# A change to a kernel

A Trainium2 kernel in Tile. Each change is traced through the code before it is run; then its result is given, and at the end why.

## The inputs

From the reference program:

~~~python
D_MODEL = 1024
BATCH = 1
SEQ = 256
DEPTH = 1
SSD_EXPAND = 2
D_INNER = SSD_EXPAND * D_MODEL
SSD_HEAD_DIM = 64
SSD_HEADS = D_INNER // SSD_HEAD_DIM
SSD_GROUPS = 8
SSD_STATE = 128
SSD_CONV = 5
SSD_CHUNK = 128
CONV_DIM = D_INNER + 2 * SSD_GROUPS * SSD_STATE
ATTN_HEAD_DIM = 64
ATTN_Q_HEADS = D_MODEL // ATTN_HEAD_DIM
ATTN_KV_HEADS = 4
ATTN_WIDTH = ATTN_Q_HEADS * ATTN_HEAD_DIM
KV_WIDTH = ATTN_KV_HEADS * ATTN_HEAD_DIM
WINDOW = 128
BLOCK = 128
N_BUCKETS = 32
MAX_DISTANCE = 128
D_FF = 4 * D_MODEL
EPS = 1e-6
IN_SPLITS = (D_INNER, CONV_DIM, 2 * SSD_HEADS, ATTN_WIDTH, KV_WIDTH, KV_WIDTH, 2 * D_MODEL)
N_IN = sum(IN_SPLITS)
GRID_W = 64
N_HEADS = 8
HEAD_DIM = 64
ATTN_WIDTH_2 = N_HEADS * HEAD_DIM
CONV_WIDTH = D_MODEL // 2
CONV_K = 3
WIN_ROWS_MAX = 8
WIN_COLS = 16
Q_COL_BLOCK = 16
KEY_COL_SPAN = 32
D_FF_2 = 4 * D_MODEL
NEG_INF = -1e30
PROJ_SPLITS = [ATTN_WIDTH_2, ATTN_WIDTH_2, ATTN_WIDTH_2, CONV_WIDTH, CONV_WIDTH, CONV_WIDTH, D_MODEL]
def setup_inputs(seed=0):
    out = dict(first_inputs(seed))
    for name, value in second_inputs(seed + 1).items():
        if name != "x":
            out[name + "_2"] = value
    return out
def setup_inputs(seed=0):
    import zlib
    import numpy as np
    out = dict(_drawn_inputs(seed))
    spreads = {}
    factors = {'attn_sink': 8.0,
     'norm1_g_2': 4.884,
     'q_norm_g_2': 64.0,
     'k_norm_g_2': 64.0,
     'norm2_g_2': 35.408,
     'rpb_2': 8.0}
    for name, (base, spread) in spreads.items():
        noise = np.random.default_rng([zlib.crc32(name.encode()), seed]).standard_normal(out[name].shape)
        drawn = base * np.exp(spread * noise) if base else spread * noise
        out[name] = __import__('jax').numpy.asarray(drawn.astype(out[name].dtype))
    for name, factor in factors.items():
        out[name] = (out[name] * factor).astype(out[name].dtype)
    return out
~~~

## The kernel

This version passes the check below. Parts that the changes do not touch are left out, as marked.

~~~python
import math
from contextlib import ExitStack
import numpy as np
import concourse.bass as bass
import concourse.tile as tile
from concourse import mybir
from concourse._compat import with_exitstack
F32 = mybir.dt.float32
F32R = mybir.dt.float32r
AF = mybir.ActivationFunctionType
ALU = mybir.AluOpType
AX = mybir.AxisListType
PSUM = bass.MemoryType.PSUM
DRAM = bass.MemoryType.DRAM
P = 128
T = 256
D = 1024
EPS = 1e-6
NEG = -1e30
def shape_constants():
    c = {}
    s = np.arange(P)
# ... lines 23 to 46 left out
def block_kernel(ctx: ExitStack, tc: tile.TileContext, a: dict):
    nc = tc.nc
    act, dve, pool, pe, sync = nc.scalar, nc.vector, nc.gpsimd, nc.tensor, nc.sync
    dbg = a.get("dbg", {})
    def dump(name, ap):
        if name in dbg:
            sync.dma_start(out=dbg[name], in_=ap)
    const = ctx.enter_context(tc.tile_pool(name="const", bufs=1))
    res = ctx.enter_context(tc.tile_pool(name="res", bufs=1))
    tiny = ctx.enter_context(tc.tile_pool(name="tiny", bufs=2))
    dram = ctx.enter_context(tc.tile_pool(name="dram", bufs=1, space=DRAM))
    pmm = ctx.enter_context(tc.tile_pool(name="pmm", bufs=3, space=PSUM))
    psm = ctx.enter_context(tc.tile_pool(name="psm", bufs=5, space=PSUM))
    NW, NX, NF = 6, 2, 8
    wp = ctx.enter_context(tc.tile_pool(name="wp", bufs=NW))
    def bank(tag="sm"):
        if tag == "mm":
            t = pmm.tile([P, 512], F32, tag="mm", name="mm")
        else:
            t = psm.tile([P, 512], F32, tag="sm", name="sm")
        return t
    def pair(name, nt, pl, tag=None):
        hi = pl.tile([P, nt, T], F32R, name=name + "_h", tag=(tag or name) + "_h")
        lo = pl.tile([P, nt, T], F32R, name=name + "_l", tag=(tag or name) + "_l")
        return hi, lo
    def halves_of(out, x, scale=None):
        hi, lo = out
        if scale is None:
            act.activation(out=hi, in_=x, func=AF.Copy)
            dve.tensor_tensor(out=lo, in0=x, in1=hi.bitcast(F32), op=ALU.subtract)
        else:
            act.activation(out=hi, in_=x, func=AF.Copy, scale=scale)
            dve.scalar_tensor_tensor(out=lo, in0=x, scalar=scale, in1=hi.bitcast(F32), op0=ALU.mult, op1=ALU.subtract)
    w_in, w_2 = a["w_in"][0], a["w_in_2"][0]
    S3 = slice(None)
    units = []
    for_half = []
    def unit(name, srcs, shape, cut, where="w"):
        units.append(dict(name=name, srcs=srcs, shape=shape, cut=cut, where=where))
    def rows(w, k0, nk, c0, ncol):
        return w[k0 * P:(k0 + nk) * P, c0:c0 + ncol].rearrange("(k p) n -> p k n", p=P)
    def cols_unit(name, w, c0, where="w"):
        unit(name, [((S3,), rows(w, 0, 8, c0, 256))], [8, 256], 1, where)
    def q_unit(m, jp, where):
        c0 = 6208 + 512 * m + 128 * jp
        unit("q%d%d" % (m, jp), [((S3, S3, hf), rows(w_in, 0, 8, c0 + 256 * hf, 128)) for hf in range(2)],
             [8, 2, 128], 2, where)
    def chunk_units(name, w, c0, where="w"):
        for u in range(2):
            unit("%s%d" % (name, u), [((S3,), rows(w, 4 * u, 4, c0, 512))], [4, 512], 0, where)
    HELD = 3
    def row_units(name, w, nk):
        for u in range(nk // 2):
            unit("%s%d" % (name, u), [((S3,), rows(w, 2 * u, 2, 0, D))], [2, D], 0, "f" if u >= nk // 2 - HELD else "w")
# ... lines 101 to 120 left out
    for u in range(4):
        unit("ao%d" % u, [((slice(64 * i, 64 * i + 64), slice(4 * m, 4 * m + 4)), wa[i, m][:, :, 256 * u:256 * u + 256])
                          for i in range(2) for m in range(2)], [8, 256], 1)
    row_units("wo", a["w_o"][0], 8)
    def mlp_units(name, w1, w2):
        chunk_units(name + "c", w1, 0)
        unit(name + "d", [((S3,), rows(w1, 0, 8, 512, 256))], [8, 256], 0)
        for u in range(3, 16):
            cols_unit("%si%d" % (name, u), w1, 256 * u)
        row_units(name + "o", w2, 32)
# ... lines 131 to 135 left out
    for u in range(2):
        for n, c in (("cc", 2048), ("ch", 2560), ("cb", 1536)):
            cols_unit("%s%d" % (n, u), w_2, c + 256 * u)
    for n, c in (("ga2", 3072), ("gb2", 4096)):
# ... lines 140 to 150 left out
    def load():
        u = units[state["loaded"]]
        raw = wp.tile([P, *u["shape"]], F32, tag="raw", name="raw_" + u["name"], bufs=3)
        for ix, ap in u["srcs"]:
            sync.dma_start(out=raw[ix], in_=ap)
        raws[state["loaded"]] = raw
        state["loaded"] += 1
    def split():
        j = state["split"]
        if j >= 2 * len(units):
            return False
        u = units[j // 2]
        where = u["where"]
        if where == "x":
            where = "x" if free["x"] else "w"
        if not free[where] or (u["where"] == "x" and not pools.get("x")):
            return False
        free[where] -= 1
        while state["loaded"] <= j // 2:
            load()
        raw = raws[j // 2]
        n = u["shape"][u["cut"]] // 2
        ix = [S3] * (len(u["shape"]) + 1)
        ix[u["cut"] + 1] = slice((j % 2) * n, (j % 2 + 1) * n)
        s2 = list(u["shape"])
        s2[u["cut"]] = n
        nm = "%s_%d" % (u["name"], j % 2)
        pl, th, tl, nb = {"w": (wp, "whi", "wlo", NW), "x": (pools.get("x"), "xhi", "xlo", NX),
                          "f": (pools.get("f"), "fh", "fl", NF)}[where]
        hi = pl.tile([P, *s2], F32R, tag=th, name="wh_" + nm, bufs=nb)
        lo = pl.tile([P, *s2], F32R, tag=tl, name="wl_" + nm, bufs=nb)
# ... lines 182 to 188 left out
        state["split"] += 1
        return True
    def take(name):
        j = state["used"]
        assert units[j // 2]["name"] == name, (units[j // 2]["name"], name)
        while state["split"] <= j:
            assert split(), name
        for _ in range(2):
            if not split():
                break
        state["used"] += 1
        return ready.pop(j), owner[j]
    def done(*hs):
        for _, where in hs:
            free[where] += 1
    side = []
    def tick():
        for s in list(side):
            try:
                next(s)
            except StopIteration:
                side.remove(s)
    def drain():
        while side:
            tick()
    def feat(ps, w, xT, k0, nk, first, last, sl=None):
        wh, wl = w
        xh, xl = xT
        for k in range(nk):
            lh = wh[:, k] if sl is None else wh[:, k, sl]
            ll = wl[:, k] if sl is None else wl[:, k, sl]
            f = first and k == 0
            e = last and k == nk - 1
            pe.matmul(ps, lh, xh[:, k0 + k, :], start=f, stop=False)
            pe.matmul(ps, lh, xl[:, k0 + k, :], start=False, stop=False)
            pe.matmul(ps, ll, xh[:, k0 + k, :], start=False, stop=e)
    def tok(ps, w, xT, t, k0, nk, first, last):
        wh, wl = w
        xh, xl = xT
        q = slice(t * P, (t + 1) * P)
        for k in range(nk):
            f = first and k == 0
            e = last and k == nk - 1
            pe.matmul(ps, xh[:, k0 + k, q], wh[:, k], start=f, stop=False)
            pe.matmul(ps, xl[:, k0 + k, q], wh[:, k], start=False, stop=False)
            pe.matmul(ps, xh[:, k0 + k, q], wl[:, k], start=False, stop=e)
    def flat(w):
        return tuple(e.rearrange("p k o n -> p k (o n)") if len(e.shape) == 4 else e for e in w)
    def product(name, xT, post=None):
        ps = bank("mm")
        for i in range(2):
            h = take(name)
            feat(ps[:, i * T:(i + 1) * T], flat(h[0]), xT, 0, 8, True, True)
            done(h)
            if post:
                post(ps, i)
            tick()
        return ps
    def tok_product(name, xT):
        ps = bank("mm")
        hs = [take(name), take(name)]
        for t in range(2):
            for i in range(2):
                tok(ps[:, t * T:(t + 1) * T], hs[i][0], xT, t, 4 * i, 4, i == 0, i == 1)
            if t:
                done(*hs)
            tick()
        return ps
    xin = a["x"].rearrange("b (t p) d -> p (b t) d", p=P)
    c1 = ctx.enter_context(ExitStack())
    yp = c1.enter_context(tc.tile_pool(name="yp", bufs=1))
    yF = yp.tile([P, 16, T], F32, name="yF")
    q = yp.tile([P, 8, T], F32, name="q")
    k = yp.tile([P, 2, T], F32, name="k")
    v = yp.tile([P, 2, T], F32, name="v")
    c2 = c1.enter_context(ExitStack())
    cq = c2.enter_context(tc.tile_pool(name="cq", bufs=1))
    pools["x"] = c2.enter_context(tc.tile_pool(name="wx", bufs=NX))
    free["x"] = NX
    c0 = c2.enter_context(ExitStack())
    sp0 = c0.enter_context(tc.tile_pool(name="sp0", bufs=1))
    half = const.tile([P, 4], F32, name="half")
    pool.memset(half, -0.5)
    ones = const.tile([P, P], F32, name="ones")
    pool.memset(ones, 1.0)
    vr = sp0.tile([P, 2, P], F32, name="vr")
    pool.memset(vr[:, 1, :], 0.0)
    g_row = sp0.tile([1, D], F32, name="g_row")
    ident = const.tile([P, P], F32, name="ident")
    x0 = [sp0.tile([P, D], F32, name="x0%d" % t) for t in range(2)]
    sync.dma_start(out=g_row, in_=a["pre_mix_norm"])
    sync.dma_start(out=x0[0], in_=xin[:, 0, :])
    sync.dma_start(out=ident, in_=a["c_ident"])
    sync.dma_start(out=x0[1], in_=xin[:, 1, :])
    load()
    vr2 = a["conv_w"][0].rearrange("k o (t p) -> (k o t) p", p=P)
    sync.dma_start(out=vr[:, 0, :], in_=vr2[0:128])
    sync.dma_start(out=vr[0:32, 1, :], in_=vr2[128:160])
    sync.dma_start(out=vr[32:64, 1, :], in_=a["conv_b"][0].rearrange("(t p) -> t p", p=P))
    sync.dma_start(out=vr[64:80, 1, :], in_=a["b_gate"][0].rearrange("(t p) -> t p", p=P))
    sync.dma_start(out=vr[80:96, 1, :], in_=a["ssd_norm"][0].rearrange("(t p) -> t p", p=P))
    sync.dma_start(out=vr[96:108, 1, :], in_=a["conv_w_2"][0].rearrange("k (t p) -> (k t) p", p=P))
    dt_raw = cq.tile([P, 8, 64], F32, name="dt_raw")
    sync.dma_start(out=dt_raw, in_=rows(w_in, 0, 8, 6144, 64))
    load()
    tri = const.tile([P, 2, P], F32, name="tri")
    sync.dma_start(out=tri, in_=a["c_tri"])
    def bcast(name, ap, n, pl=const, tag=None, eng=sync):
        t = pl.tile([P, n], F32, name=name, tag=tag or name)
        eng.dma_start(out=t, in_=ap.rearrange("(o n) -> o n", o=1).broadcast_to([P, n]))
        return t
    def gain(name, pl):
        return bcast("g_" + name, a[name][0], D, pl, "gain")
    alog = bcast("alog", a["a_log"][0].rearrange("r h -> (r h)"), 64, eng=sync)
    dskip = bcast("dskip", a["d_skip"][0], 32, eng=sync)
    sink = bcast("sink", a["attn_sink"][0], 16, eng=sync)
    dtb = const.tile([64, 1], F32, name="dtb")
    sync.dma_start(out=dtb, in_=a["dt_bias"][0].rearrange("r (h o) -> (r h) o", o=1))
    def rstd(ss, n, width, name):
        ms = tiny.tile([P, n], F32, tag="ms%d" % n, name="ms_" + name)
        dve.tensor_scalar(out=ms, in0=ss, scalar1=1.0 / width, scalar2=EPS, op0=ALU.mult, op1=ALU.add)
        r = tiny.tile([P, n], F32, tag="rs%d" % n, name="rs_" + name)
        pool.tensor_tensor(out=r, in0=ms, in1=half[:, 0:1].broadcast_to([P, n]) if n > 4 else half[:, 0:n], op=ALU.pow)
        return r
    HC = [slice(0, 512), slice(512, 1024)]
    def norm(src, t, g, name, pl):
        ss = tiny.tile([P, 1], F32, tag="ss", name="ss_%s%d" % (name, t))
        h = pl.tile([P, D], F32, tag="hn", name="hn_%s%d" % (name, t), bufs=2)
        act.activation(out=h, in_=src, func=AF.Square, accum_out=ss)
        r = rstd(ss, 1, D, "%s%d" % (name, t))
        for n, c in enumerate(HC):
            dve.scalar_tensor_tensor(out=h[:, c], in0=src[:, c], scalar=r[:, 0:1], in1=g[n], op0=ALU.mult, op1=ALU.mult)
        return h
    def transposes(src, dst, t):
        for h in range(2):
            ps = bank()
            for j in range(4):
                kk = 4 * h + j
                pe.transpose(ps[:, j * P:(j + 1) * P], src[:, kk * P:(kk + 1) * P], ident)
            o = (S3, slice(4 * h, 4 * h + 4), slice(t * P, (t + 1) * P))
            halves_of((dst[0][o], dst[1][o]), ps.rearrange("p (j t) -> p j t", j=4))
    hT = pair("hT", 8, res, "xT")
    gp = []
    for n, c in enumerate(HC):
        ps = bank("mm")
        pe.matmul(ps, ones[0:1, :], g_row[:, c], start=True, stop=True)
        gp.append(ps)
    for t in range(2):
        h = norm(x0[t], t, gp, "a", sp0)
        transposes(h, hT, t)
    vecs = const.tile([P, 2 * P], F32, name="vecs")
    ps = bank()
    for j in range(2):
        pe.transpose(ps[:, j * P:(j + 1) * P], vr[:, j, :], ident)
    act.activation(out=vecs, in_=ps[:, 0:2 * P], func=AF.Copy)
    c0.close()
    s2 = c2.enter_context(tc.tile_pool(name="s2", bufs=1))
    def conv_w(kk, t):
        return vecs[:, kk * 32 + t:kk * 32 + t + 1]
    def conv_b(t):
        return vecs[:, 160 + t:161 + t]
    def ssd_norm(t):
        return vecs[:, 208 + t:209 + t]
    def conv_w2(kk, t):
        return vecs[:, 224 + 4 * kk + t:225 + 4 * kk + t]
    bgh = const.tile([P, 16], F32, name="bgh")
    dve.tensor_scalar(out=bgh, in0=vecs[:, 192:208], scalar1=0.5, scalar2=None, op0=ALU.mult)
    bvd = dram.tile([16, 512], F32, name="bvd")
    def distances():
        tab = const.tile([32, 16], F32, name="tab")
        sync.dma_start(out=tab, in_=a["rel_bias_table"])
        oneh = yp.tile([P, 512], F32, name="oneh", tag="sg", bufs=8)[0:32]
        sync.dma_start(out=oneh, in_=a["c_onehot"])
        band = yp.tile([P, 512], F32, name="band", tag="sg", bufs=8)[0:16]
        sync.dma_start(out=band, in_=a["c_band"])
        yield
        yield
        yield
        ps = bank()
        pe.matmul(ps[0:16, :], tab, oneh, start=True, stop=True)
        dve.tensor_tensor(out=band, in0=ps[0:16, :], in1=band, op=ALU.add)
        sync.dma_start(out=bvd, in_=band)
    def gates(name, f0):
        sg = yp.tile([P, 2, T], F32, tag="sg", name=name, bufs=8)
        def post(ps, i):
            act.activation(out=sg[:, i, :], in_=ps[:, i * T:(i + 1) * T], func=AF.Tanh, bias=bgh[:, f0 + i:f0 + i + 1],
                           scale=0.5)
        product(name, hT, post)
        return sg
    def q_product(m, jp):
        f = 4 * m + 2 * jp
        def post(ps, i):
            act.activation(out=q[:, f + i, :].rearrange("p (b t) -> p b t", b=2),
                           in_=ps[:, i * T:(i + 1) * T].rearrange("p (b t) -> p b t", b=2)[:, :, ::-1],
                           func=AF.Copy, scale=0.125)
        product("q%d%d" % (m, jp), hT, post)
    dt = cq.tile([P, 2, 64], F32, name="dt")
    cs = cq.tile([P, 2, 64], F32, name="cs")
    ve = cq.tile([P, 2, 64], F32, name="ve")
    us = cq.tile([P, 2, 32], F32, name="us")
    csd = dram.tile([64, T], F32, name="csd")
    def step_sizes():
        dth = cq.tile([P, 8, 64], F32R, name="dt_h")
        dtl = cq.tile([P, 8, 64], F32R, name="dt_l")
        halves_of((dth, dtl), dt_raw)
        ps = bank()
        feat(ps[0:64, 0:T], (dth, dtl), hT, 0, 8, True, True)
        dtT = cq.tile([64, T], F32, name="dtT")
        act.activation(out=dtT, in_=ps[0:64, 0:T], func=AF.Identity, bias=dtb[:, 0:1])
        act.activation(out=alog, in_=alog, func=AF.Exp)
        yield
        ps = bank()
        for t in range(2):
            pe.transpose(ps[:, t * 64:(t + 1) * 64], dtT[:, t * P:(t + 1) * P], ident[0:64, 0:64])
        vv = ps[:, 0:P]
        e = cq.tile([P, P], F32, name="sp_e")
        act.activation(out=e, in_=vv, func=AF.Abs)
        act.activation(out=e, in_=e, func=AF.Exp, scale=-1.0)
        m = cq.tile([P, P], F32, name="sp_m")
        dve.tensor_scalar(out=m, in0=vv, scalar1=0.0, scalar2=None, op0=ALU.max)
        z = cq.tile([P, P], F32, name="sp_z")
        dve.tensor_scalar(out=z, in0=e, scalar1=2.0, scalar2=None, op0=ALU.add)
        dve.reciprocal(out=z, in_=z)
        dve.tensor_tensor(out=z, in0=z, in1=e, op=ALU.mult)
        w = cq.tile([P, P], F32, name="sp_w")
        dve.tensor_tensor(out=w, in0=z, in1=z, op=ALU.mult)
        qq = cq.tile([P, P], F32, name="sp_q")
        dve.tensor_scalar(out=qq, in0=w, scalar1=1.0 / 15, scalar2=None, op0=ALU.mult)
        for n in (13, 11, 9, 7, 5, 3):
            dve.scalar_tensor_tensor(out=qq, in0=qq, scalar=1.0 / n, in1=w, op0=ALU.add, op1=ALU.mult)
        dve.scalar_tensor_tensor(out=qq, in0=qq, scalar=1.0, in1=z, op0=ALU.add, op1=ALU.mult)
        dve.scalar_tensor_tensor(out=dt.rearrange("p t h -> p (t h)"), in0=qq, scalar=2.0, in1=m,
                                 op0=ALU.mult, op1=ALU.add)
        dump("dt", dt)
        av = cq.tile([P, 2, 64], F32, name="av")
        dve.scalar_tensor_tensor(out=av, in0=dt, scalar=-1.0,
                                 in1=alog[:, None, :].broadcast_to([P, 2, 64]),
                                 op0=ALU.mult, op1=ALU.mult)
        yield
        yield
        yield
        pr = bank()
        for t in range(2):
            pe.matmul(pr[0:64, t * T:(t + 1) * T], av[:, t, :], tri.rearrange("p r l -> p (r l)"),
                      start=True, stop=True)
        csT = cq.tile([64, T], F32, name="csT")
        prv = pr.rearrange("p (t r l) -> p t r l", t=2, r=2)
        csTv = csT.rearrange("p (t l) -> p t l", t=2)
        act.activation(out=csTv[0:32], in_=prv[0:32, :, 0, :], func=AF.Copy, scale=-1.0)
        act.activation(out=csTv[32:64], in_=prv[32:64, :, 1, :], func=AF.Copy, scale=-1.0)
        sync.dma_start(out=csd, in_=csT)
        pc = bank()
        for r in range(2):
            for t in range(2):
                o = t * 64 + r * 32
                pe.matmul(pc[:, o:o + 32], tri[:, r, :], av[:, t, r * 32:(r + 1) * 32], start=True, stop=True)
        pe.matmul(pc[:, 128:256], ones, av.rearrange("p t h -> p (t h)"), start=True, stop=True)
        act.activation(out=cs.rearrange("p t h -> p (t h)"), in_=pc[:, 0:128], func=AF.Copy)
        ue = cq.tile([P, 2, 64], F32, name="ue")
        act.activation(out=ue, in_=cs, func=AF.Exp)
        dve.tensor_tensor(out=ve.rearrange("p t h -> p (t h)"), in0=pc[:, 128:256],
                          in1=cs.rearrange("p t h -> p (t h)"), op=ALU.subtract)
        act.activation(out=ve, in_=ve, func=AF.Exp)
        pool.tensor_copy(out=us[:, 0, :], in_=ue[:, 0, 32:64])
        pool.tensor_copy(out=us[:, 1, :], in_=ue[:, 1, 0:32])
        dump("cs", cs)
        csbs.append(load_cs(0))
    def load_cs(g):
        csb = s2.tile([P, 2, 4, T], F32, tag="csb", name="csb%d" % g)
        for r in range(2):
            h0 = r * 32 + 4 * g
            sync.dma_start(out=csb[:, r], in_=csd[h0:h0 + 4, :].rearrange("(o h) l -> o h l", o=1)
                           .broadcast_to([P, 4, T]))
        return csb
    csbs, gts = [], []
    def conv(ps, i, f, acc):
        pv = ps[:, i * T:(i + 1) * T]
        act.activation(out=acc, in_=pv, func=AF.Identity, bias=conv_b(f), scale=conv_w(2, f))
        for kk, o in ((0, -2), (1, -1), (3, 1), (4, 2)):
            a0, a1 = max(0, -o), T - max(0, o)
            dve.scalar_tensor_tensor(out=acc[:, a0:a1], in0=pv[:, a0 + o:a1 + o], scalar=conv_w(kk, f),
                                     in1=acc[:, a0:a1], op0=ALU.mult, op1=ALU.add)
    def decays(g):
        csb = csbs.pop()
        gt = s2.tile([P, 2, 2, 4, P], F32, tag="gt", name="gt%d" % g)
        gts.append(gt)
        for c in range(2):
            for r in range(2):
                for h in range(4):
                    col = r * 32 + 4 * g + h
                    act.activation(out=gt[:, c, r, h, :], in_=csb[:, r, h, c * P:(c + 1) * P], func=AF.Relu,
                                   bias=cs[:, c, col:col + 1])
                if c == 1 and r == 1 and g < 7:
                    csbs.append(load_cs(g + 1))
                yield
    def scan(g, ft, zs):
        hs = slice(4 * g, 4 * g + 4)
        hb = slice(32 + 4 * g, 36 + 4 * g)
        px = bank()
        for t in range(2):
            for j in range(2):
                pe.transpose(px[:, t * T + j * P:t * T + (j + 1) * P], ft[:, j, t * P:(t + 1) * P], ident)
        pb = bank()
        for c in range(2):
            pe.matmul(pb[:, c * T:(c + 1) * T], ft[:, 2, c * P:(c + 1) * P], ft[:, 3, :], start=True, stop=True)
        pxv = px.rearrange("p (t h d) -> p t h d", t=2, h=4)
        def scaled(name, col):
            o = s2.tile([P, 2, 4, 64], F32, tag=name, name="%s%d" % (name, g))
            dve.tensor_tensor(out=o, in0=pxv, in1=col.broadcast_to([P, 2, 4, 64]), op=ALU.mult)
            return o
        xf = scaled("xf", dt[:, :, hs][:, :, :, None])
        xb = scaled("xb", dt[:, :, hb][:, :, :, None])
        xv = s2.tile([P, 2, 4, 64], F32, tag="xv", name="xv%d" % g)
        for c, (xx, hh) in enumerate(((xf, hs), (xb, hb))):
            pool.tensor_tensor(out=xv[:, c], in0=xx[:, c], in1=ve[:, c, hh][:, :, None].broadcast_to([P, 4, 64]),
                               op=ALU.mult)
        off = s2.tile([P, 2, P], F32, tag="off", name="off%d" % g)
        act.activation(out=off.rearrange("p c l -> p (c l)"), in_=pb[:, P:3 * P], func=AF.Copy)
        cbm = s2.tile([P, 2, 2, P], F32, tag="cbm", name="cbm%d" % g)
        for c in range(2):
            dve.tensor_tensor(out=cbm[:, c], in0=pb[:, c * 3 * P:c * 3 * P + P][:, None, :].broadcast_to([P, 2, P]),
                              in1=tri, op=ALU.mult)
        yield
        y = scaled("y", dskip[:, hs][:, None, :, None])
        gt = gts.pop()
        for c in range(2):
            gf = gt[:, c].rearrange("p r h l -> p (r h l)")
            act.activation(out=gf, in_=gf, func=AF.Exp, scale=-1.0)
            dve.tensor_tensor(out=gt[:, c], in0=gt[:, c], in1=cbm[:, c][:, :, None, :].broadcast_to([P, 2, 4, P]),
                              op=ALU.mult)
        yield
        yo = bank()
        pe.matmul(yo[:, T:2 * T], off[:, 0, :], xv[:, 0].rearrange("p h d -> p (h d)"), start=True, stop=True)
        pe.matmul(yo[:, 0:T], off[:, 1, :], xv[:, 1].rearrange("p h d -> p (h d)"), start=True, stop=True)
        yield
        yd = bank()
        for c in range(2):
            for h in range(4):
                o = yd[:, c * T + h * 64:c * T + (h + 1) * 64]
                pe.matmul(o, gt[:, c, 0, h, :], xf[:, c, h, :], start=True, stop=False)
                pe.matmul(o, gt[:, c, 1, h, :], xb[:, c, h, :], start=False, stop=True)
            if c == 0:
                yt = s2.tile([P, 2, 4, 64], F32, tag="yt", name="yt%d" % g)
                dve.tensor_tensor(out=yt, in0=yo.rearrange("p (t h d) -> p t h d", t=2, h=4),
                                  in1=us[:, :, hs][:, :, :, None].broadcast_to([P, 2, 4, 64]), op=ALU.mult)
                dve.tensor_tensor(out=y, in0=y, in1=yt, op=ALU.add)
            yield
        yf = y.rearrange("p t h d -> p (t h d)")
        ytf = yt.rearrange("p t h d -> p (t h d)")
        dve.tensor_tensor(out=yf, in0=yd, in1=yf, op=ALU.add)
        dve.tensor_tensor(out=yf, in0=yf, in1=zs.rearrange("p t d -> p (t d)"), op=ALU.mult)
        ss = tiny.tile([P, 2], F32, tag="ssg", name="ssg%d" % g)
        for t in range(2):
            act.activation(out=ytf[:, t * T:(t + 1) * T], in_=yf[:, t * T:(t + 1) * T], func=AF.Square,
                           accum_out=ss[:, t:t + 1])
        r = rstd(ss, 2, 256, "g%d" % g)
        for t in range(2):
            dve.tensor_scalar(out=yf[:, t * T:(t + 1) * T], in0=yf[:, t * T:(t + 1) * T], scalar1=r[:, t:t + 1],
                              scalar2=None, op0=ALU.mult)
        yield
        yield
        py = bank()
        for j in range(2):
            for t in range(2):
                pe.transpose(py[:, j * T + t * P:j * T + (t + 1) * P], yf[:, t * T + j * P:t * T + (j + 1) * P], ident)
        for j in range(2):
            f = 2 * g + j
            act.activation(out=yF[:, f, :], in_=py[:, j * T:(j + 1) * T], func=AF.Copy, scale=ssd_norm(f))
    sgs = {}
    for g in range(8):
        ft = s2.tile([P, 4, T], F32, tag="ft", name="ft%d" % g, bufs=2)
        product("xs%d" % g, hT, lambda ps, i: conv(ps, i, 2 * g + i, ft[:, i, :]))
        if g == 0:
            side.append(step_sizes())
            tick()
        product("bc%d" % g, hT, lambda ps, i: conv(ps, i, 16 + 8 * i + g, ft[:, 2 + i, :]))
        if g == 0:
            side.append(distances())
        else:
            side.append(decays(g))
        ps = tok_product("z%d" % g, hT)
        zs = s2.tile([P, 2, T], F32, tag="zs", name="zs%d" % g, bufs=2)
        act.activation(out=ft.rearrange("p i t -> p (i t)"), in_=ft.rearrange("p i t -> p (i t)"), func=AF.Silu)
        act.activation(out=zs.rearrange("p i t -> p (i t)"), in_=ps, func=AF.Silu)
        for e in extras[g]:
            if e == "k":
                product("k", hT,
                        lambda ps, i: act.activation(out=k[:, i, :], in_=ps[:, i * T:(i + 1) * T], func=AF.Copy))
            elif e == "v":
                ps = tok_product("v", hT)
                act.activation(out=v.rearrange("p m t -> p (m t)"), in_=ps, func=AF.Copy)
                side.append(decays(0))
            elif e[0] == "g":
                sgs[e] = gates(e, 2 * int(e[2]))
            else:
                q_product(*e)
        side.append(scan(g, ft, zs))
    for u in range(4):
        sgs["ga%d" % u] = gates("ga%d" % u, 8 + 2 * u)
# ... lines 588 to 592 left out
    ap_ = c3.enter_context(tc.tile_pool(name="ap", bufs=1))
    s3 = c3.enter_context(tc.tile_pool(name="s3", bufs=2))
    yT = pair("yT", 16, ap_)
    for i in range(8):
        fs = slice(2 * i, 2 * i + 2)
        halves_of((yT[0][:, fs, :], yT[1][:, fs, :]), yF[:, fs, :])
    attnT = pair("attnT", 8, ap_)
    def toeplitz(h):
        t = s3.tile([P, 384], F32, tag="toep", name="toep%d" % h, bufs=4)
        full = bvd[h:h + 1, :]
        sync.dma_start(out=t, in_=bass.AP(full.tensor, full.offset, [[1, P], [1, 384]]))
        return t
    def softmax_rows(lg, mx, den, sk, sinks, pl, n):
        dve.tensor_reduce(out=mx, in_=lg, op=ALU.max, axis=AX.X)
        if sinks is None:
            dve.tensor_scalar(out=mx, in0=mx, scalar1=-1.0, scalar2=None, op0=ALU.mult)
        else:
            for i in range(2):
                dve.tensor_scalar(out=mx[:, i, :], in0=mx[:, i, :], scalar1=sinks[i], scalar2=-1.0,
                                  op0=ALU.max, op1=ALU.mult)
                dve.tensor_scalar(out=sk[:, i, :], in0=mx[:, i, :], scalar1=sinks[i], scalar2=None, op0=ALU.add)
        for i in range(2):
            for b in range(2):
                act.activation(out=lg[:, i, b, :], in_=lg[:, i, b, :], func=AF.Exp, bias=mx[:, i, b:b + 1],
                               accum_out=den[:, i, b:b + 1])
        if sinks is not None:
            act.activation(out=sk, in_=sk, func=AF.Exp)
            dve.tensor_tensor(out=den, in0=den, in1=sk, op=ALU.add)
        dve.reciprocal(out=den, in_=den)
        for i in range(2):
# ... lines 623 to 625 left out
    def attention(f, qT, kT, km, bias_of, sinks, vT, vcol, dst, blocks, pl, wait):
        lg = pl.tile([P, 2, 2, T], F32, tag="lg", name="lg%d" % f)
        mx = tiny.tile([P, 2, 2], F32, tag="mx", name="mx%d" % f)
        sk = tiny.tile([P, 2, 2], F32, tag="sk", name="sk%d" % f)
        den = tiny.tile([P, 2, 2], F32, tag="den", name="den%d" % f)
        for i in range(2):
            hp = slice(64 * i, 64 * i + 64)
            bias = bias_of(i)
            ps = bank()
            for b in range(2):
                pe.matmul(ps[:, b * T:(b + 1) * T], qT[hp, f, b * P:(b + 1) * P], kT[hp, km, :], start=True, stop=True)
            for b in range(2):
                dve.tensor_tensor(out=lg[:, i, b, :], in0=ps[:, b * T:(b + 1) * T], in1=bias(b), op=ALU.add)
        softmax_rows(lg, mx, den, sk, sinks, pl, f)
        for _ in range(wait):
            yield
        pTs = []
        for i in range(2):
            pt = bank()
            for kb in range(2):
                for b in range(2):
                    pe.transpose(pt[:, kb * T + b * P:kb * T + (b + 1) * P], lg[:, i, b, kb * P:(kb + 1) * P], ident)
            pT = pl.tile([P, 2, T], F32, tag="pT", name="pT%d%d" % (f, i))
            act.activation(out=pT.rearrange("p k t -> p (k t)"), in_=pt, func=AF.Copy)
            pTs.append(pT)
        yield
        po = bank()
        for i in range(2):
            for kb in range(2):
                c = vcol(i)
                pe.matmul(po[64 * i:64 * i + 64, 0:T], vT[:, kb, c:c + 64], pTs[i][:, kb, :], start=kb == 0, stop=kb == 1)
        ov = po[:, 0:T].rearrange("p (b t) -> p b t", b=blocks)[:, :, ::-1]
        halves_of(tuple(e[:, f, :].rearrange("p (b t) -> p b t", b=blocks) for e in dst), ov)
    def attend(f):
        m, jj = f // 4, f % 4
        def bias_of(i):
            tp = toeplitz(8 * m + 4 * i + jj)
            return lambda b: tp[:, P - P * b:P - P * b + T]
        h0 = 8 * m + jj
        return attention(f, q, k, m, bias_of, [sink[:, h0 + 4 * i:h0 + 4 * i + 1] for i in range(2)], v,
                         lambda i: (2 * m + i) * 64, attnT, 2, s3, 3)
    steps = [0]
    def start_attention():
        while steps[0] >= 0:
            for f in range(8):
                if steps[0] == (7 * f) // 4:
                    side.append(attend(f))
            steps[0] += 1
            yield
    side.append(start_attention())
    tick()
    for n in range(8):
        ps = bank("mm")
        for i in range(2):
            h = take("so%d" % n)
# ... lines 681 to 683 left out
        o = sgs["gs%d" % (n // 2)][:, n % 2, :]
        dve.scalar_tensor_tensor(out=o, in0=o, scalar=1.0, in1=ps[:, 0:T], op0=ALU.add, op1=ALU.mult)
    steps[0] = -1
    drain()
    dump("attnT", attnT[0].bitcast(F32))
    mixT = pair("mixT", 8, res, "xT")
    for u in range(4):
        fs = slice(2 * u, 2 * u + 2)
        ps = product("ao%d" % u, attnT)
        ga, gs = (sgs["%s%d" % (n, u)].rearrange("p i t -> p (i t)") for n in ("ga", "gs"))
        dve.scalar_tensor_tensor(out=ga, in0=ga, scalar=1.0, in1=ps, op0=ALU.add, op1=ALU.mult)
        dve.tensor_tensor(out=ga, in0=ga, in1=gs, op=ALU.add)
        halves_of((mixT[0][:, fs, :], mixT[1][:, fs, :]), sgs["ga%d" % u], scale=0.5)
    c1.close()
    sp = ctx.enter_context(tc.tile_pool(name="sp", bufs=2))
    x = sp.tile([P, 2, D], F32, name="x", bufs=1)
    for t in range(2):
        sync.dma_start(out=x[:, t, :], in_=xin[:, t, :])
    def row_product(name, xs, nk, use=None):
        po = [[bank("mm"), bank("sm")], [bank("sm"), bank("sm")]]
        def mm(t, kk, h):
            (xh, xl), kx = xs(kk)
            wh, wl = h[0]
            qs = slice(t * P, (t + 1) * P)
            for n, c in enumerate(HC):
                pe.matmul(po[t][n], xh[:, kx, qs], wh[:, 0, c], start=kk == 0, stop=False)
                pe.matmul(po[t][n], xl[:, kx, qs], wh[:, 0, c], start=False, stop=False)
                pe.matmul(po[t][n], xh[:, kx, qs], wl[:, 0, c], start=False, stop=kk == nk - 1)
        held = []
        for kk in range(nk):
            h = take("%s%d" % (name, kk // 2))
            mm(0, kk, h)
            if kk >= nk - 2 * HELD:
                held.append((kk, h))
            else:
                mm(1, kk, h)
# ... lines 720 to 722 left out
            tick()
        yield po[0]
        for kk, h in held:
            mm(1, kk, h)
# ... lines 727 to 729 left out
        if use:
            for _ in range(2):
                use()
        yield po[1]
    def post_norm(po, t, g, name):
        f = sp.tile([P, D], F32, tag="hn", name="pn_%s%d" % (name, t))
        ss = tiny.tile([P, 2], F32, tag="ss2", name="ss2_%s%d" % (name, t))
        for n, c in enumerate(HC):
            act.activation(out=f[:, c], in_=po[n], func=AF.Square, accum_out=ss[:, n:n + 1])
        s1 = tiny.tile([P, 1], F32, tag="ss", name="s1_%s%d" % (name, t))
        dve.tensor_tensor(out=s1, in0=ss[:, 0:1], in1=ss[:, 1:2], op=ALU.add)
        r = rstd(s1, 1, D, "%s%d" % (name, t))
        for n, c in enumerate(HC):
            dve.scalar_tensor_tensor(out=f[:, c], in0=po[n], scalar=r[:, 0:1], in1=g[:, c], op0=ALU.mult, op1=ALU.mult)
            dve.tensor_tensor(out=x[:, t, c], in0=x[:, t, c], in1=f[:, c], op=ALU.add)
    def add_x(po, t):
        for n, c in enumerate(HC):
            dve.tensor_tensor(out=x[:, t, c], in0=po[n], in1=x[:, t, c], op=ALU.add)
    def first_chunks(xT, chunks, turn0, turn1, use):
        got = [(nm, wd, [take(n) for n in names]) for nm, wd, names in chunks]
        turn0()
        for t in range(2):
            if t == 1:
                turn1()
            for nm, wd, hs in got:
                ps = bank("mm")
                nk = 8 // len(hs)
                for i, h in enumerate(hs):
                    tok(ps[:, 0:wd], h[0], xT, t, i * nk, nk, i == 0, i == len(hs) - 1)
                    if i % 2:
                        tick()
                side.append(use(ps, t, nm, wd))
                next(side[-1])
                if t:
                    done(*hs)
    def mlp(name, w2_nk, xT, turn0, turn1, mp):
        fT = []
        with tc.tile_pool(name="ms" + name, bufs=2) as ms:
            def part(kk):
                if kk // 4 == len(fT):
                    free["f"] -= 1
                    fT.append((mp.tile([P, 4, T], F32R, tag="fh", name="fh%s%d" % (name, kk), bufs=NF),
                               mp.tile([P, 4, T], F32R, tag="fl", name="fl%s%d" % (name, kk), bufs=NF)))
                return fT[kk // 4], kk % 4
            def square(ps, n, wd):
                r = ms.tile([P, 512], F32, tag="relu", name="relu" + n)[:, 0:wd]
                act.activation(out=r, in_=ps, func=AF.Relu)
                dve.tensor_tensor(out=r, in0=r, in1=r, op=ALU.mult)
                return r
            def use(ps, t, c, wd):
                r = square(ps[:, 0:wd], "%sc%d%d" % (name, c, t), wd)
                yield
                yield
                pt = bank()
                nt = wd // P
                for j in range(nt):
                    pe.transpose(pt[:, j * P:(j + 1) * P], r[:, j * P:(j + 1) * P], ident)
                f, j0 = part(c // P)
                o = (S3, slice(j0, j0 + nt), slice(t * P, (t + 1) * P))
                halves_of((f[0][o], f[1][o]), pt[:, 0:wd].rearrange("p (j t) -> p j t", j=nt))
# ... lines 790 to 798 left out
            def used():
                free["f"] += 1
            yield from row_product(name + "o", part, 32, used)
    uT = pair("uT", 8, res, "xT")
    def turned(h, dst):
        return lambda t: transposes(h.pop(t), dst, t)
    with tc.tile_pool(name="h2", bufs=1) as h2p, tc.tile_pool(name="mpA", bufs=1) as mp:
# ... lines 806 to 809 left out
        hh = {}
        def finish1(t, po):
            post_norm(po, t, g1, "pm")
            hh[t] = norm(x[:, t, :], t, [g2[:, c] for c in HC], "h2", sp)
# ... lines 814 to 825 left out
    mgp = ctx.enter_context(tc.tile_pool(name="mgp", bufs=1))
    mgT = pair("mgT", 8, mgp)
    c4 = ctx.enter_context(ExitStack())
    bp = c4.enter_context(tc.tile_pool(name="bp", bufs=1))
    s4 = c4.enter_context(tc.tile_pool(name="s4", bufs=2))
    bias = bp.tile([P, 8, 6, 64], F32, name="bias", tag="bias")
# ... lines 832 to 836 left out
    cols = bp.tile([P, 64], F32, name="cols")
# ... lines 838 to 842 left out
    q2 = bp.tile([P, 4, T], F32, name="q2")
    k2 = bp.tile([P, 4, T], F32, name="k2")
    v2 = bp.tile([P, 2, 512], F32, name="v2")
    def head_norm(ps, t, c, wd):
        dst, gg = (q2, gq) if c < 512 else (k2, gk)
# ... lines 848 to 851 left out
        qs = s4.tile([P, 8, 64], F32, tag="qs", name="qs" + n)[:, 0:nh]
        sq = s4.tile([P, 8, 64], F32, tag="sq", name="sq" + n)[:, 0:nh]
        act.activation(out=qs, in_=ps[:, 0:wd].rearrange("p (h d) -> p h d", d=64), func=AF.Copy)
        act.activation(out=sq, in_=qs, func=AF.Square)
        ss = tiny.tile([P, 8], F32, tag="ssq", name="ssq" + n)
# ... lines 857 to 863 left out
        pt = bank()
# ... lines 865 to 876 left out
    hs = [take("k21"), take("k21")]
# ... lines 878 to 885 left out
    pb = [bank("mm"), bank("mm")]
# ... lines 887 to 897 left out
    def attend2(f):
        bh = bf[:, 12 * f:12 * f + 12]
        dve.tensor_tensor(out=bh, in0=bh, in1=cols[:, None, :].broadcast_to([P, 12, 64]), op=ALU.add)
        def bias_of(i):
            return lambda b: bias[:, 2 * f + i, 2 - 2 * b:6 - 2 * b, :].rearrange("p j c -> p (j c)")
        return attention(f, q2, k2, f, bias_of, None, v2, lambda i: (2 * f + i) * 64, at2, 4, s4, 3)
    cvT = pair("cvT", 4, bp)
    def short_conv(u):
        pc = product("cc%d" % u, uT)
        z = s4.tile([P, 2, T], F32, tag="qs", name="cz%d" % u)
# ... lines 908 to 911 left out
        r = s4.tile([P, 2, T], F32, tag="sq", name="cr%d" % u)
# ... lines 913 to 919 left out
        pb = product("cb%d" % u, uT)
# ... lines 921 to 925 left out
    def start_attention2():
        while steps[0] >= 0:
            if steps[0] % 3 == 0 and steps[0] < 12:
                side.append(attend2(steps[0] // 3))
            steps[0] += 1
            yield
# ... lines 932 to 935 left out
    sa = bp.tile([P, 8, T], F32, name="sa")
    sb = bp.tile([P, 8, T], F32, name="sb", tag="bias")
    for n, dst in (("ga2", sa), ("gb2", sb)):
# ... lines 939 to 943 left out
    for nm, src, dst in (("cv", cvT, sb), ("at", at2, sa)):
# ... lines 945 to 959 left out
    mp = ctx.enter_context(tc.tile_pool(name="mpC", bufs=1))
# ... lines 961 to 971 left out
_INS = [
# ... lines 973 to 977 left out
_OUT = (1, T, D)
def kernel(**inputs):
# ... lines 980 to 983 left out
    data = {n: np.ascontiguousarray(inputs[n]) for n in _INS}
    data.update(shape_constants())
    for name, v in data.items():
        arrays["in_%s_dram" % name] = v
        aps[name] = nc.dram_tensor("in_%s_dram" % name, v.shape, mybir.dt.from_np(v.dtype), kind="ExternalInput").ap()
    aps["out"] = nc.dram_tensor("out_0_dram", _OUT, F32, kind="ExternalOutput").ap()
# ... lines 990 to 994 left out
~~~

## The check

Each version is built for the chip and then run in the instruction-level simulator with its race detector on. The run must end, and the outputs must be finite and agree with the reference within bounds. A version can fail by a data race, a semaphore race, a deadlock, NaN or inf, wrong values, a read of memory that it has not written, or a refusal by the build. The simulator fills memory that was never written with NaN and refuses most reads of bytes that still belong to an earlier tile. Tile gives a tile its slot at its first write; tiles of one tag take their slots in the order in which the code first writes them, while other ready work may be reordered; a deadlock over slots is found when the kernel is built.

## Change 1, to the kernel above

~~~diff
--- before.py
+++ after.py
@@ -293,6 +293,8 @@
     load()
     tri = const.tile([P, 2, P], F32, name="tri")
     sync.dma_start(out=tri, in_=a["c_tri"])
+    strict = const.tile([P, P], F32, name="strict")
+    dve.tensor_tensor(out=strict, in0=tri[:, 1, :], in1=ident, op=ALU.subtract)
     def bcast(name, ap, n, pl=const, tag=None, eng=sync):
         t = pl.tile([P, n], F32, name=name, tag=tag or name)
         eng.dma_start(out=t, in_=ap.rearrange("(o n) -> o n", o=1).broadcast_to([P, n]))
@@ -386,6 +388,8 @@
     cs = cq.tile([P, 2, 64], F32, name="cs")
     ve = cq.tile([P, 2, 64], F32, name="ve")
     us = cq.tile([P, 2, 32], F32, name="us")
+    dv = cq.tile([P, 2, 32], F32, name="dv")
+    ld = cq.tile([P, 2, 64], F32, name="ld")
     csd = dram.tile([64, T], F32, name="csd")
     def step_sizes():
         dth = cq.tile([P, 8, 64], F32R, name="dt_h")
@@ -434,8 +438,8 @@
         csT = cq.tile([64, T], F32, name="csT")
         prv = pr.rearrange("p (t r l) -> p t r l", t=2, r=2)
         csTv = csT.rearrange("p (t l) -> p t l", t=2)
-        act.activation(out=csTv[0:32], in_=prv[0:32, :, 0, :], func=AF.Copy, scale=-1.0)
-        act.activation(out=csTv[32:64], in_=prv[32:64, :, 1, :], func=AF.Copy, scale=-1.0)
+        act.activation(out=csTv[0:32], in_=prv[0:32, :, 0, :], func=AF.Copy)
+        act.activation(out=csTv[32:64], in_=prv[32:64, :, 1, :], func=AF.Copy)
         sync.dma_start(out=csd, in_=csT)
         pc = bank()
         for r in range(2):
@@ -451,6 +455,12 @@
         act.activation(out=ve, in_=ve, func=AF.Exp)
         pool.tensor_copy(out=us[:, 0, :], in_=ue[:, 0, 32:64])
         pool.tensor_copy(out=us[:, 1, :], in_=ue[:, 1, 0:32])
+        dve.tensor_scalar(out=ld, in0=dt, scalar1=1e-37, scalar2=None, op0=ALU.max)
+        act.activation(out=ld, in_=ld, func=AF.Ln)
+        dve.tensor_tensor(out=ld, in0=ld, in1=cs, op=ALU.subtract)
+        for c in range(2):
+            hc = slice(32 * c, 32 * c + 32)
+            pool.tensor_tensor(out=dv[:, c, :], in0=dt[:, c, hc], in1=ve[:, c, hc], op=ALU.mult)
         dump("cs", cs)
         csbs.append(load_cs(0))
     def load_cs(g):
@@ -461,6 +471,7 @@
                            .broadcast_to([P, 4, T]))
         return csb
     csbs, gts = [], []
+    before = strict.bitcast(mybir.dt.int32)[:, None, :].broadcast_to([P, 4, P])
     def conv(ps, i, f, acc):
         pv = ps[:, i * T:(i + 1) * T]
         act.activation(out=acc, in_=pv, func=AF.Identity, bias=conv_b(f), scale=conv_w(2, f))
@@ -470,20 +481,24 @@
                                      in1=acc[:, a0:a1], op0=ALU.mult, op1=ALU.add)
     def decays(g):
         csb = csbs.pop()
-        gt = s2.tile([P, 2, 2, 4, P], F32, tag="gt", name="gt%d" % g)
-        gts.append(gt)
+        gt = s2.tile([P, 2, 4, P], F32, tag="gt", name="gt%d" % g)
         for c in range(2):
-            for r in range(2):
+            pt = bank()
+            pv = pt.rearrange("p (h l) -> p h l", h=4)
+            for r, dst in ((0, gt[:, c]), (1, pv)):
                 for h in range(4):
                     col = r * 32 + 4 * g + h
-                    act.activation(out=gt[:, c, r, h, :], in_=csb[:, r, h, c * P:(c + 1) * P], func=AF.Relu,
-                                   bias=cs[:, c, col:col + 1])
+                    act.activation(out=dst[:, h, :], in_=csb[:, r, h, c * P:(c + 1) * P], func=AF.Identity,
+                                   bias=ld[:, c, col:col + 1])
                 if c == 1 and r == 1 and g < 7:
                     csbs.append(load_cs(g + 1))
                 yield
+            dve.copy_predicated(out=gt[:, c], mask=before, data=pv)
+        gf = gt.rearrange("p c h l -> p (c h l)")
+        act.activation(out=gf, in_=gf, func=AF.Exp)
+        gts.append(gt)
     def scan(g, ft, zs):
         hs = slice(4 * g, 4 * g + 4)
-        hb = slice(32 + 4 * g, 36 + 4 * g)
         px = bank()
         for t in range(2):
             for j in range(2):
@@ -496,37 +511,37 @@
             o = s2.tile([P, 2, 4, 64], F32, tag=name, name="%s%d" % (name, g))
             dve.tensor_tensor(out=o, in0=pxv, in1=col.broadcast_to([P, 2, 4, 64]), op=ALU.mult)
             return o
-        xf = scaled("xf", dt[:, :, hs][:, :, :, None])
-        xb = scaled("xb", dt[:, :, hb][:, :, :, None])
-        xv = s2.tile([P, 2, 4, 64], F32, tag="xv", name="xv%d" % g)
-        for c, (xx, hh) in enumerate(((xf, hs), (xb, hb))):
-            pool.tensor_tensor(out=xv[:, c], in0=xx[:, c], in1=ve[:, c, hh][:, :, None].broadcast_to([P, 4, 64]),
-                               op=ALU.mult)
-        off = s2.tile([P, 2, P], F32, tag="off", name="off%d" % g)
-        act.activation(out=off.rearrange("p c l -> p (c l)"), in_=pb[:, P:3 * P], func=AF.Copy)
-        cbm = s2.tile([P, 2, 2, P], F32, tag="cbm", name="cbm%d" % g)
+        xc = s2.tile([P, 2, 4, 64], F32, tag="xc", name="xc%d" % g)
+        act.activation(out=xc, in_=pxv, func=AF.Copy)
+        cb = s2.tile([P, 2, T], F32, tag="cb", name="cb%d" % g)
+        act.activation(out=cb.rearrange("p c l -> p (c l)"), in_=pb, func=AF.Copy)
+        xv = scaled("xv", dv[:, :, hs][:, :, :, None])
+        own = tiny.tile([P, 2, 4], F32, tag="own", name="own%d" % g)
+        cd = tiny.tile([P, 2], F32, tag="cd", name="cd%d" % g)
+        dg = s2.tile([P, P], F32, tag="dg", name="dg%d" % g)
         for c in range(2):
-            dve.tensor_tensor(out=cbm[:, c], in0=pb[:, c * 3 * P:c * 3 * P + P][:, None, :].broadcast_to([P, 2, P]),
-                              in1=tri, op=ALU.mult)
-        yield
-        y = scaled("y", dskip[:, hs][:, None, :, None])
+            dve.tensor_tensor_reduce(out=dg, in0=pb[:, c * 3 * P:c * 3 * P + P], in1=ident, scale=1.0, scalar=0.0,
+                                     op0=ALU.mult, op1=ALU.add, accum_out=cd[:, c:c + 1])
+            dve.scalar_tensor_tensor(out=own[:, c, :], in0=dt[:, c, 32 + 4 * g:36 + 4 * g], scalar=cd[:, c:c + 1],
+                                     in1=dskip[:, hs], op0=ALU.mult, op1=ALU.add)
+        y = scaled("y", own[:, :, :, None])
+        yield
+        while not gts:
+            yield
         gt = gts.pop()
         for c in range(2):
-            gf = gt[:, c].rearrange("p r h l -> p (r h l)")
-            act.activation(out=gf, in_=gf, func=AF.Exp, scale=-1.0)
-            dve.tensor_tensor(out=gt[:, c], in0=gt[:, c], in1=cbm[:, c][:, :, None, :].broadcast_to([P, 2, 4, P]),
-                              op=ALU.mult)
+            dve.tensor_tensor(out=gt[:, c], in0=gt[:, c],
+                              in1=cb[:, c, c * P:(c + 1) * P][:, None, :].broadcast_to([P, 4, P]), op=ALU.mult)
         yield
         yo = bank()
-        pe.matmul(yo[:, T:2 * T], off[:, 0, :], xv[:, 0].rearrange("p h d -> p (h d)"), start=True, stop=True)
-        pe.matmul(yo[:, 0:T], off[:, 1, :], xv[:, 1].rearrange("p h d -> p (h d)"), start=True, stop=True)
+        pe.matmul(yo[:, T:2 * T], cb[:, 0, P:T], xv[:, 0].rearrange("p h d -> p (h d)"), start=True, stop=True)
+        pe.matmul(yo[:, 0:T], cb[:, 1, 0:P], xv[:, 1].rearrange("p h d -> p (h d)"), start=True, stop=True)
         yield
         yd = bank()
         for c in range(2):
             for h in range(4):
                 o = yd[:, c * T + h * 64:c * T + (h + 1) * 64]
-                pe.matmul(o, gt[:, c, 0, h, :], xf[:, c, h, :], start=True, stop=False)
-                pe.matmul(o, gt[:, c, 1, h, :], xb[:, c, h, :], start=False, stop=True)
+                pe.matmul(o, gt[:, c, h, :], xc[:, c, h, :], start=True, stop=True)
             if c == 0:
                 yt = s2.tile([P, 2, 4, 64], F32, tag="yt", name="yt%d" % g)
                 dve.tensor_tensor(out=yt, in0=yo.rearrange("p (t h d) -> p t h d", t=2, h=4),
~~~

### Trace

1. The diff, hunk by hunk.
- `strict` [P,P] in `const`: `tri[:, 1, :]` minus `ident`.
- `dv` [P,2,32] and `ld` [P,2,64] in `cq`.
- `csT` loses `scale=-1.0`, so `csd` and `csb` change sign.
- `ld` is ln(max(dt, 1e-37)) - cs; `dv` is dt*ve for forward heads in chunk 0 and backward heads in chunk 1.
- `before`: `strict` as int32, broadcast over 4 heads.
- `decays`: `gt` becomes [P,2,4,P]. The backward exponent goes to a bank of tag `sm`, then come a predicated copy and one Exp. `gts.append` moves to the end.
- `scan`: `xf`, `xb`, `off`, `cbm` go; `xc`, `cb`, `dg`, `own`, `cd` come; `y` moves before the first yield; `while not gts: yield` is added; `yd` takes one matmul per head and chunk.

2. Who writes the inputs of `strict`? `ident` and `tri` are both filled by `sync.dma_start` lines above the subtraction. It is an SBUF-only fp32 operation. `c_tri` itself is built in left-out `shape_constants`. The printed use gives its meaning: `tri[:, r, :]` makes `cs`, and `ve` is total minus `cs`. Forward this gives the sum over s' > s, and the mirrored backward form sums over s' < s when both triangles include the diagonal. With that layout `strict` is 1 for s > l and +0 elsewhere. As int32 these are 0x3f800000 and 0.

3. Does the sign change leave another reader of the old sign? `csd` is read only in `load_cs`, and `csb` only in `decays`. The old value was exp(-relu(cs_s - cs_l)). The new exponent is cs_l + ln dt_s - cs_s, so its exponential is dt_s*exp(cs_l - cs_s). The old product carried dt in `xf` or `xb`; the new one uses unscaled `xc`. The factors agree.

4. Can removing Relu overflow? Take s = 100, l = 3 in the forward half: cs_l - cs_s is positive and can be large. `copy_predicated` replaces exactly s > l with the backward exponent before `AF.Exp` runs. At s = 3, l = 100 the forward exponent stays and is at most about ln dt. The huge numbers remain finite until overwritten. The 1e-37 floor keeps Ln off zero, and its exponential is negligible. No inf follows.

5. The diagonal now has only forward dt. `dg` multiplies `pb[:, c*384:c*384+128]` by `ident` and sums: columns 0:128 for c = 0 and 384:512 for c = 1, the own-chunk blocks. `own` is dt_b*cd + dskip, with `32 + 4 * g:36 + 4 * g` running 32:36 at g = 0, 48:52 at g = 4 and 60:64 at g = 7. Multiplication by `pxv` restores the missing backward diagonal and the skip term.

6. Cross-chunk terms: old `off` columns 128:384 were (c0, l 128:256) and (c1, l 0:128). New `cb[:, 0, P:T]` and `cb[:, 1, 0:P]` are the same blocks. `dv[:, 0]` uses heads 0:32 and `dv[:, 1]` uses heads 32:64, matching old `hs` and `hb`. Shapes are [P,2,4,1] broadcast to [P,2,4,64].

7. Operand legality. The predicated copy has one PSUM tensor, `pv`, with mask and output in SBUF. `tensor_tensor_reduce` has one PSUM input and `ident` in SBUF. The Trainium skill allows one PSUM tensor input on VectorE. ScalarE writes fp32 into the new bank, which the skill's PSUM page permits as a 4-byte dtype. Pool touches only `dt`, `ve`, `dv`, all SBUF. All start at partition 0. The builders' acceptance of these exact arguments is not printed, but nothing in the operands conflicts.

8. Written before read? `step_sizes` runs one tick after `xs0`, two in `bc0` and two in `z0`; the fifth writes `ld`, `dv` and loads `csb0`. `decays(0)` is appended only in the extras after `z0`. `gt[:, c]` is filled whole by r = 0, and `pv` whole by r = 1, before the copy. Both are complete.

9. Can `scan` pop the wrong or an unfinished `gt`? Take g >= 1 without extras. The z ticks give decay steps 1 and 2; the xs ticks give 3 and 4; scan's second visit finds `gts` empty and yields. The next tick finishes the decay and appends, then scan pops, since the decay stands earlier in `side`. With an extra the append comes before scan's second visit. The same loop covers `decays(0)`. For g = 7 no new decay follows, and the loop ends likewise.

10. The delayed case shifts scan by one tick. Does it close a slot cycle on `gt`, one slot? At the first `z(g+1)` tick scan(g) emits `yd` c = 0, then decays(g+1) emits its first write to new `gt`. The c = 1 matmuls reading old `gt` come a tick later. They need old `gt`, `xc` and a `yd` bank already written, nothing from the new decay. The waiting ACT write can be passed by that ready work, so there is no cycle.

11. `y` has one slot and is written earlier. With a delay and no extras, scan(g+1) may emit its `y` before scan(g)'s `py` transposes. Those need only old `yf` and one `sm` bank. `px`, `pb` and one `pt` occupy three of five, so `py` gets a slot; `px` then frees once new `y` is written. No cycle here either. The new `pt` is held over one yield, until its predicated copy, while `px` is no longer needed beyond `scan`'s first part.

12. PSUM flags: each `yd` region has `start=True, stop=True`, at disjoint columns, so clearing bank bits harms no open accumulation. ScalarE's earlier writes in a reused bank are overwritten by a starting matmul. `yt` uses `yo` as before.

13. Reuse of `csb`: `load_cs(g + 1)` follows all 16 reads of the old tile in code, so its DMA waits for their release. Space: `gt` drops from 8192 to 4096 bytes; `cbm` and `xb` free 4096 more; `cb` and `dg` add 1536 over `off`. `const` grows 512 bytes for all phases; the total cannot be formed.

14. Weighing: algebra, diagonal and masks close. The riskiest new access is the first write of the next `gt` ahead of the old one's last matmul; `pe.matmul(o, gt[:, c, h, :], xc[:, c, h, :], start=True, stop=True)` depends on nothing behind it, which closes it. Residual doubt lies in left-out `extras`, the later phases' space and builder arguments. The forecast is a pass.

Verdict before the run: it passes the check (chance of passing: 81 in 100).

### Result

The version passed the check.

## Why change 1 passed

A near version produced NaN or inf:

~~~text
NonfiniteError: dt.float32@gt0_688_set:[[1024, 128], [1, 1024]]_acted has 398 nonfinite elements, 0.30364990234375%
~~~

From that version to this one:

~~~diff
--- before.py
+++ after.py
@@ -483,5 +483,4 @@
         csb = csbs.pop()
         gt = s2.tile([P, 2, 4, P], F32, tag="gt", name="gt%d" % g)
-        gts.append(gt)
         for c in range(2):
             pt = bank()
@@ -498,4 +497,5 @@
         gf = gt.rearrange("p c h l -> p (c h l)")
         act.activation(out=gf, in_=gf, func=AF.Exp)
+        gts.append(gt)
     def scan(g, ft, zs):
         hs = slice(4 * g, 4 * g + 4)
@@ -527,4 +527,6 @@
         y = scaled("y", own[:, :, :, None])
         yield
+        while not gts:
+            yield
         gt = gts.pop()
         for c in range(2):
~~~

The riskiest place is the handoff of `gt` between two generators. For a group without an extra, `decays(g)` gets two ticks in `tok_product` before `scan(g, ft, zs)` is appended. At scan's second visit, decays is only at its fourth yield: the last `dve.copy_predicated` and the Exp over `gf` are still to come. `while not gts:` makes scan yield there. `gts.append(gt)` after `act.activation(out=gf, in_=gf, func=AF.Exp)` publishes only a finished tile, so the product with `cb` follows the Exp.

The near version appended `gt` before filling it and had no loop. Scan then multiplied exponents by `cb`, and decays later took the Exp of those products. A negative `cb` times a large negative exponent exceeds the fp32 range of Exp. The message names `gt0`, an `acted` result over 128 by 1024 elements, exactly `gf`; 398 of 131072 is 0.30365 per cent. Likely one product followed `v` in the left-out `extras`, which gives `decays(0)` the same lead of two ticks. With no lead, scan would have read `gt[:, 1]` unwritten. The deciding rule is the code's trace order: dependencies follow the order of emission, so the accesses are ordered, but in the wrong sequence. The message confirms the effect.

The trace in hindsight. The forecast was right. Step 9 decided it: it counted decay steps 1 and 2 in the z ticks, 3 and 4 in the xs ticks, and found that scan must yield once before the append. The recount agrees, as do five `step_sizes` visits, 16 `csb` reads and the byte figures 4096 and 1536. Step 14 ranked the next `gt` write as riskiest, while the near run points at step 9's handoff. Step 2 inferred the layout of `tri`, built in left-out `shape_constants`, from its printed use; steps 9 and 10 rest for group 0 on left-out `extras`. The pass settles builder acceptance, space, slot cycles and the mask layout for this build and simulator. The chip is not run.

To carry over. When a change moves an in-place operation on a shared tile from the consumer generator into the producer, count both generators' ticks. Check that the tile is published after that operation and that the consumer yields until then.
